# A change to a kernel

A Trainium2 kernel in Tile for eight cores. Each change is traced through the code before it is run; then its result is given, and at the end why.

## The inputs

From the reference program:

~~~python
D_MODEL = 2048
BATCH = 1
SEQ = 256
DEPTH = 1
CHUNK = 64
PLE_DIM = 256
EPS = 1e-6
GLA_HEADS = 4
GLA_DK = D_MODEL // (2 * GLA_HEADS)
GLA_DV = D_MODEL // GLA_HEADS
GLA_LOWRANK = 16
GLA_TAU = 16.0
DN_HEADS = 16
DN_DK = D_MODEL // DN_HEADS
DN_DV = D_MODEL // DN_HEADS
DN_CONV = 4
D_FF = 4 * D_MODEL
GLA_QK = GLA_HEADS * GLA_DK
GLA_V = GLA_HEADS * GLA_DV
DN_QK = DN_HEADS * DN_DK
DN_V = DN_HEADS * DN_DV
DN_QKV = 2 * DN_QK + DN_V
IN_SPLITS = (GLA_QK, GLA_QK, GLA_V, GLA_V, GLA_LOWRANK, DN_QKV, DN_V, DN_HEADS, DN_HEADS, D_MODEL, D_MODEL)
D_IN = 2 * GLA_QK + 2 * GLA_V + GLA_LOWRANK + DN_QKV + DN_V + 2 * DN_HEADS + 2 * D_MODEL
kernel_name = "hybrid_gla_gated_deltanet_block"
_first_inputs = setup_float32
~~~

The reference program's inputs, by name, type and shape, before any split over the cores:

~~~text
x: bfloat16 [1, 256, 2048]
p: bfloat16 [1, 1, 256, 256]
g_mix: bfloat16 [1, 2048]
w_in: bfloat16 [1, 2048, 18480]
gla_w2: bfloat16 [1, 16, 1024]
gla_b: bfloat16 [1, 1024]
gla_norm: bfloat16 [1, 512]
dn_conv: bfloat16 [1, 4, 6144]
dn_a_log: bfloat16 [1, 16]
dn_dt_bias: bfloat16 [1, 16]
dn_norm: bfloat16 [1, 128]
w_out: bfloat16 [1, 2048, 2048]
g_mlp: bfloat16 [1, 2048]
w_up: bfloat16 [1, 2048, 8192]
w_down: bfloat16 [1, 8192, 2048]
g_ple: bfloat16 [1, 2048]
w_ple_gate: bfloat16 [1, 2048, 2048]
w_ple_proj: bfloat16 [1, 256, 2048]
g_final: bfloat16 [2048]
~~~

## The kernel

This version passes the check below. Parts that the changes do not touch are left out, as marked.

~~~python
import numpy as np
import concourse.bass as bass
from concourse import mybir
A = mybir.AluOpType
AF = mybir.ActivationFunctionType
F32 = mybir.dt.float32
F16 = mybir.dt.float16
BF = mybir.dt.bfloat16
AX = ("core_a", "core_b", "hbm")
PAIR = ("core_a", "core_b")
# ... lines 11 to 23 stand in the diff
        "g_ple": (None, AX),
        "g_final": (AX,),
        "dn_a_log": (None, AX),
        "dn_dt_bias": (None, AX),
        "gla_w2": (None, None, PAIR),
# ... lines 29 to 37 left out
        ((i // 32 == j // 32) & (i // 16 != j // 16)).astype(np.float32),
        ((i // 64 == j // 64) & (i // 32 != j // 32)).astype(np.float32),
        (i // 64 != j // 64).astype(np.float32),
    ]
    return np.concatenate(parts, axis=1).astype(np.float16)
# ... lines 43 to 49 stand in the diff
    V, S, G, T = nc.vector, nc.scalar, nc.gpsimd, nc.tensor
    def kt(shape, dt, name):
        return keep.tile(shape, dt, name=name)
    def wt(shape, dt, tag, bufs=None):
        return work.tile(shape, dt, name=tag, tag=tag, bufs=bufs)
    def wslot(shape):
        return wts.tile(shape, BF, name="w", tag="w")
    def big(shape, dt):
        return wts.tile(shape, dt, name="w", tag="w")
    def m2(shape, dt):
        return keep.tile(shape, dt, name="m2", tag="m2", bufs=6)
    def pa(shape=(128, 2, 256), dt=F32):
        return pacc.tile(list(shape), dt, name="acc", tag="acc")
    def ps(shape, dt=F32):
        return psm.tile(list(shape), dt, name="sm", tag="sm")
    S.preload_act_table_set("natural_log_exp_and_others")
    gall = [kt([8, 128], F32, f"gall{b}") for b in range(2)]
# ... lines 67 to 87 stand in the diff
    V.memset(hT[:, 0, 0:1], 0.0)
    for b in range(2):
        nc.sync.dma_start(out=xs[:, b, :], in_=x[b * 128:(b + 1) * 128, :])
    grow = kt([16, 128], BF, "grow")
    S.dma_start(out=grow[:], in_=ins["g_mix"][0].rearrange("(k p) -> k p", p=128))
    glabr = kt([2, 128], BF, "glabr")
    S.dma_start(out=glabr[:], in_=ins["gla_b"][0].rearrange("(k p) -> k p", p=128))
    w2 = kt([16, 256], BF, "w2")
    S.dma_start(out=w2[:], in_=ins["gla_w2"][0])
    dtb = kt([128, 2], BF, "dtb")
    S.dma_start(out=dtb[:], in_=ins["dn_dt_bias"][0:1, :].to_broadcast([128, 2]))
# ... lines 99 to 101 left out
    G.memset(id32[:], 0.0)
    G.affine_select(out=id32[:], in_=id32[:], compare_op=A.not_equal, fill=1.0, base=0, pattern=[[-1, 128]], channel_multiplier=1)
    id16 = kt([128, 128], F16, "id16")
    V.tensor_copy(id16[:], id32[:])
    idb = kt([128, 128], BF, "idb")
    V.tensor_copy(idb[:], id32[:])
    w_in = ins["w_in"][0]
# ... lines 109 to 116 stand in the diff
    def small(shape, name, src, dt=BF, dst=None):
        t = kt(shape, dt, name)
        nc.sync.dma_start(out=t[:], in_=src)
        return t
    crow = kt([12, 256], BF, "crow")
    for part in range(3):
        nc.sync.dma_start(out=crow[part * 4:part * 4 + 4, :], in_=ins["dn_conv"][0][:, bass.ds(pid * 256 + part * 2048, 256)])
    load_w("dk", C_DQ + 2048)
    wsm = kt([128, 16, 48], BF, "wsm")
# ... lines 126 to 136 stand in the diff
    vrow = kt([7, 128], BF, "vrow")
    nc.sync.dma_start(out=vrow[4:6, :],
                      in_=ins["gla_norm"][0:1, bass.ds((pid % 2) * 256, 256)].rearrange("a (k p) -> (a k) p", p=128))
# ... lines 140 to 166 stand in the diff
    V.memset(ones32[:], 1.0)
    epsc = kt([128, 4], F32, "epsc")
    V.memset(epsc[:, 0:1], EPS)
    V.memset(epsc[:, 1:2], 1.0)
    V.memset(epsc[:, 2:3], -0.5 * float(np.log(128.0)))
# ... lines 172 to 174 left out
    pgm = ps([128, 16], BF)
    T.transpose(pgm[:], grow[:], idb[0:16, 0:16])
    gmix = kt([128, 16], F32, "gmix")
    V.tensor_copy(gmix[:], pgm[:])
    junk = [wt([128, 1024], BF, "ke") for i in range(2)]
# ... lines 180 to 182 left out
    for b in range(2):
        S.activation(junk[0][:], xs[:, b, 0:1024], AF.Square, scale=2048.0 ** -0.5, accum_out=ss0[:, b, 0:1])
# ... lines 185 to 188 left out
        for q in range(4):
# ... lines 190 to 193 left out
            hs = slice(b * 128, b * 128 + 128)
# ... lines 195 to 211 left out
    pgb_ = ps([128, 2], BF)
    T.transpose(pgb_[:], glabr[:], idb[0:2, 0:2])
    glab = kt([128, 2], F32, "glab")
    V.tensor_copy(glab[:], pgb_[:])
    P = _Plan({"acc": 4, "mis": 4, "zc": 2, "cv": 2, "f4": 6, "hw": 4, "mm": 3})
    def acc_t(shape):
        return P.tile("acc", lambda: pacc.tile(list(shape), F32, name="acc", tag="acc"))
    def mis_t(shape, dt=F32):
        return P.tile("mis", lambda: psm.tile(list(shape), dt, name="sm", tag="sm"))
    def wk_t(pool, shape, dt=F32):
        n = {"zc": 2, "cv": 2, "f4": 6, "hw": 4}[pool]
        return P.tile(pool, lambda: work.tile(list(shape), dt, name=pool, tag=pool, bufs=n))
    def mm(n, cnt=1, fp32=False):
        return cnt * max(n / 1950.0 * (4 if fp32 else 1), 0.02)
    def ac(n, ps_=False, ap=False):
# ... lines 227 to 233 stand in the diff
        for t in range(2):
            acc = acc_t([128, 256])
            res.append(acc)
            for k0 in range(0, 16, 2):
                def fn(t=t, acc=acc, k0=k0):
                    for k in range(k0, k0 + 2):
                        if rows:
# ... lines 241 to 247 stand in the diff
    for b in range(2):
        def fn(b=b):
            for k in range(16):
                T.matmul(psml()[:, b, :], hT[:, k, b * 128:(b + 1) * 128], wsm[:, k, :], start=(k == 0), stop=(k == 15))
        P.op("T", 0.35, fn, r=["hT"], w=[psml], at=AT_["sm"], boost=30)
    sm = kt([128, 2, 20], F32, "smp")
    def fn():
        V.tensor_copy(sm[:, :, 0:16], psml()[:, :, 0:16])
        V.tensor_copy(sm[:, :, 16:18], psml()[:, :, bass.ds(vpid * 2 + 16, 2)])
        V.tensor_copy(sm[:, :, 18:20], psml()[:, :, bass.ds(vpid * 2 + 32, 2)])
    P.op("V", 0.3, fn, r=[psml], w=["sm"])
# ... lines 259 to 263 left out
    P.op("V", 0.07, lambda: V.tensor_tensor(av[:], sm[:, :, 16:18], dtb[:].unsqueeze(1).to_broadcast([128, 2, 2]), A.add), r=["sm"], w=["av"])
    P.op("V", 0.07, lambda: V.tensor_scalar(be[:], sm[:, :, 18:20], -LIM, None, A.max), r=["sm"], w=["be"])
# ... lines 266 to 269 left out
    P.op("V", 0.07, lambda: V.scalar_tensor_tensor(sp[:], av[:], 0.0, sp[:], A.max, A.add), r=["av"], w=["sp"])
    P.op("V", 0.07, lambda: V.scalar_tensor_tensor(gt[:], sp[:], -1.0, ea[:].unsqueeze(1).to_broadcast([128, 2, 2]), A.mult, A.mult), r=["sp", "ea"], w=["gt"])
# ... lines 272 to 275 left out
    def fn():
        T.matmul(pgc()[:, 0, :], U32[:, 0:128], gt[:, 0, :], start=True, stop=True)
        T.matmul(pgc()[:, 1, :], U32[:, 128:256], gt[:, 0, :], start=True, stop=False)
        T.matmul(pgc()[:, 1, :], U32[:, 0:128], gt[:, 1, :], start=False, stop=True)
    P.op("T", 0.3, fn, r=["gt"], w=[pgc], at=15.5)
    gcol = kt([128, 2, 2], F32, "gcol")
    P.op("V", 0.07, lambda: V.tensor_copy(gcol[:], pgc()[:]), r=[pgc], w=["gcol"])
    E16 = [[kt([128, 256 - 128 * b], F16, f"E{hd}{b}") for b in range(2)] for hd in range(2)]
    for hd in range(2):
        pgb = mis_t([128, 256])
        def fn(hd=hd, pgb=pgb):
            T.matmul(pgb()[:, 0:128], gt[:, 0, hd:hd + 1].to_broadcast([128, 128]), U32[:, 0:128], start=True, stop=True)
            T.matmul(pgb()[:, 128:256], gt[:, 0, hd:hd + 1].to_broadcast([128, 128]), U32[:, 128:256], start=True, stop=False)
            T.matmul(pgb()[:, 128:256], gt[:, 1, hd:hd + 1].to_broadcast([128, 128]), U32[:, 0:128], start=False, stop=True)
# ... lines 290 to 293 left out
            P.op("V", dv(W, ap=True), lambda d=d, W=W, pgb=pgb, b=b, hd=hd: V.tensor_scalar(d()[:, 0:W], pgb()[:, 128 * b:256], gcol[:, b, hd:hd + 1], 0.0, A.subtract, A.min), r=[pgb, "gcol"], w=[d])
            P.op("S", ac(W), lambda d=d, W=W: S.activation(d()[:, 0:W], d()[:, 0:W], AF.Exp), w=[d])
            P.op("G", 0.15 + W * 0.0019, lambda d=d, W=W, b=b, hd=hd: G.tensor_tensor(E16[hd][b][:], d()[:, 0:W], INCL[:, 0:W], A.mult), r=[d], w=[f"E{hd}{b}"], at=15.5)
    lrT = kt([16, 256], F16, "lrT")
    plr = mis_t([16, 256])
    def fn():
        for b in range(2):
            T.transpose(plr()[:, b * 128:(b + 1) * 128], sm[:, b, 0:16], id32[:])
    P.op("T", 0.35, fn, r=["sm"], w=[plr])
    P.op("V", 0.33, lambda: V.tensor_copy(lrT[:], plr()[:]), r=[plr], w=["lrT"])
# ... lines 304 to 313 left out
        P.op("V", dv(256, ap=True), lambda pf=pf, mn=mn, t=t: V.tensor_scalar(mn()[:], pf()[:], glab[:, t:t + 1], 0.0, A.add, A.min), r=[pf], w=[mn])
        P.op("S", ac(256), lambda lg=lg: S.activation(lg()[:], lg()[:], AF.Exp, scale=-1.0), w=[lg])
        P.op("S", ac(256, ap=True), lambda lg=lg: S.activation(lg()[:], lg()[:], AF.Ln, bias=one_ap), w=[lg, "ln"])
        P.op("V", 0.58, lambda lg=lg, mn=mn, t=t: V.tensor_tensor_scan(cum[:, t, :], mn()[:], lg()[:], 0.0, A.add, A.subtract), r=[lg, mn], w=[("cum", t)])
        def fn(t=t):
            V.tensor_scalar(refn[:, t, :, 0], mid[:, t, :, 31], -1.0 / 16, None, A.mult)
            V.tensor_scalar(refn[:, t, :, 1], mid[:, t, :, 31], 1.0 / 16, None, A.mult)
        P.op("V", 0.2, fn, r=[("cum", t)], w=[("refn", t)])
        def fn(t=t):
            for n in range(4):
                S.activation(qe[t]()[:, n * 64:(n + 1) * 64], cum[:, t, n * 64:(n + 1) * 64], AF.Exp, bias=refn[:, t, n, 0:1], scale=1.0 / 16)
# ... lines 325 to 329 left out
            def fn(t=t):
                V.memset(zc[t]()[:, 0:3], 0.0)
# ... lines 332 to 335 left out
                P.op("V", dv(256, ap=True), lambda t=t, tap=tap: V.scalar_tensor_tensor(c[t]()[:], zc[t]()[:, tap:tap + 256], cw[:, t, part * 4 + tap:part * 4 + tap + 1], c[t]()[:], A.mult, A.add), r=[zc[t]], w=[c[t]])
# ... lines 337 to 344 left out
    for hd in range(2):
        e = wk_t("f4", [128, 256])
        c = ck[hd]
        P.op("V", dv(256, True), lambda e=e, c=c: V.tensor_scalar(e()[:], c()[:], -LIM, None, A.max), r=[c], w=[e])
# ... lines 349 to 351 left out
        P.op("V", dv(256), lambda e=e, c=c, hd=hd: V.tensor_tensor(kf[:, hd, :], c()[:], e()[:], A.mult), r=[e, c], w=[("kf", hd)])
# ... lines 353 to 355 left out
        def fn(pks=pks, ksq=ksq):
            for b in range(2):
                T.matmul(pks()[:, b:b + 1], ksq()[:, b * 128:(b + 1) * 128], onesb[:, 0:1], start=True, stop=True)
# ... lines 359 to 361 left out
        P.op("V", 0.07, lambda hd=hd: V.tensor_tensor(wk[:, :, hd], rk[:, :, hd], be[:, :, hd], A.mult), r=[("rk", hd), "be"], w=[("wk", hd)])
        P.op("V", 0.07, lambda hd=hd: V.tensor_scalar(nrk[:, :, hd], rk[:, :, hd], -1.0, None, A.mult), r=[("rk", hd)], w=[("nrk", hd)])
        pbw = mis_t([128, 256])
        def fn(pbw=pbw, hd=hd):
            for b in range(2):
                T.matmul(pbw()[:, b * 128:(b + 1) * 128], wk[:, b, hd:hd + 1].to_broadcast([128, 128]), id16[:], start=True, stop=True)
        P.op("T", mm(128, 2), fn, r=[("wk", hd)], w=[pbw])
        P.op("V", dv(256), lambda pbw=pbw, hd=hd: V.tensor_tensor(kb[:, hd, :], kf[:, hd, :], pbw()[:], A.mult), r=[pbw, ("kf", hd)], w=[("kb", hd)])
# ... lines 370 to 373 left out
            P.op("V", dv(W, ap=True), lambda pk=pk, b=b, hd=hd, W=W: V.scalar_tensor_tensor(NT[b][:, hd, :], pk()[:, 0:W], nrk[:, b, hd:hd + 1], E16[hd][b][:], A.mult, A.mult), r=[pk, ("nrk", hd), f"E{hd}{b}"], w=[(f"NT{b}", hd)])
# ... lines 375 to 381 left out
        def fn():
            for hd in range(2):
                T.matmul(p()[:, hd, 0, :], l0(hd), r0_(hd), start=True, stop=True)
                T.matmul(p()[:, hd, 1, :], l1(hd), r1_(hd), start=True, stop=True)
# ... lines 386 to 393 left out
        P.op("V", dv(256, True), lambda Pm=Pm, b=b: V.tensor_tensor(Pm()[:, :, 1, :], NT[b][:, :, 0:128], BD16.unsqueeze(1).to_broadcast([128, 2, 128]), A.mult), r=[f"NT{b}"], w=[(Pm, 1)])
        pt = mis_t([128, 2, 128], F16)
        def fn(pt=pt, Pm=Pm):
            for hd in range(2):
                T.transpose(pt()[:, hd, :], Pm()[:, hd, 1, :], id16[:])
# ... lines 399 to 401 left out
            P.op("G", 0.62, lambda b=b, l=l: G.tensor_tensor(OFFT[b][l][:], NT[b][:, :, 0:128], OFFM[l].unsqueeze(1).to_broadcast([128, 2, 128]), A.mult), r=[f"NT{b}"], w=[f"off{b}{l}"])
        P.op("V", dv(512, True), lambda Pm=Pm, X=X: V.tensor_tensor(X()[:], Pm()[:], I4, A.add), r=[Pm], w=[X])
# ... lines 404 to 415 left out
                P.op("V", dv(512), lambda X2=X2, X=X, px=px: V.tensor_tensor(X2()[:], px()[:], X()[:], A.add), r=[px, X], w=[X2])
                st[b][1] = X2
    for l in range(3):
        for b in range(2):
            X = st[b][1]
            py = mis_t([128, 2, 128])
            def fn(py=py, X=X, b=b, l=l):
                for hd in range(2):
                    T.matmul(py()[:, hd, :], OFFT[b][l][:, hd, :], X()[:, hd, 0, :], start=True, stop=True)
# ... lines 425 to 430 left out
                P.op("V", dv(512), lambda X2=X2, X=X, px=px: V.tensor_tensor(X2()[:], px()[:], X()[:], A.add), r=[px, X], w=[X2])
# ... lines 432 to 434 left out
                def fn(px=px, Y=Y, X=X):
                    for hd in range(2):
                        T.matmul(px()[:, hd, :], Y()[:, hd, :], X()[:, hd, 1, :], start=True, stop=True)
                P.op("T", mm(128, 2), fn, r=[X, Y], w=[px])
                XI = kt([128, 2, 128], F16, f"XI{b}")
                P.op("V", dv(256), lambda XI=XI, px=px, X=X: V.tensor_tensor(XI[:], px()[:], X()[:, :, 1, :], A.add), r=[px, X], w=[f"XI{b}"])
# ... lines 441 to 444 left out
        P.op("V", dv(256), lambda: V.scalar_tensor_tensor(out[:, t, :], e()[:], 1.0, c()[:], A.add, A.mult), r=[e, c], w=[(key, t)])
# ... lines 446 to 450 left out
    for hd in range(2):
# ... lines 452 to 457 left out
            P.op("V", dv(W, ap=True), lambda pq=pq, b=b, hd=hd, W=W: V.scalar_tensor_tensor(PT[b][:, hd, :], pq()[:, 0:W], rk[:, b, hd:hd + 1], E16[hd][b][:], A.mult, A.mult), r=[pq, ("rk", hd), f"E{hd}{b}"], w=[(f"PT{b}", hd)])
# ... lines 459 to 462 left out
    for hd in range(2):
        silu2(cv_[hd], vf, "vf", hd)
        pvr = mis_t([128, 2, 128], F16)
        def fn(hd=hd, pvr=pvr):
            for b in range(2):
                T.transpose(pvr()[:, b, :], vf[:, hd, b * 128:(b + 1) * 128], id16[:])
# ... lines 469 to 474 left out
    P.op("V", 0.07, lambda: V.tensor_copy(vcol[:], pv()[:]), r=[pv], w=["vcol"])
    gmlp, gple, glan, dnn = vcol[:, 0:2], vcol[:, 2:4], vcol[:, 4:6], vcol[:, 6:7]
    gmx = kt([128, 2], F32, "gmx")
    nn = kt([128, 3], F32, "nn")
    P.op("V", 0.75, lambda: V.tensor_reduce(gmx[:, 0:1], nrm[:], axis=mybir.AxisListType.X, op=A.max, apply_absolute_value=True), w=["gmx"], at=37.0)
    def fn():
        V.tensor_scalar(gmx[:, 0:1], gmx[:, 0:1], 1e-30, None, A.max)
        V.reciprocal(gmx[:, 1:2], gmx[:, 0:1])
        V.tensor_scalar(nn[:, 0:2], glan, gmx[:, 1:2], 0.25, A.mult, A.mult)
        V.tensor_scalar(nn[:, 2:3], dnn, gmx[:, 1:2], 0.25, A.mult, A.mult)
# ... lines 485 to 495 left out
        P.op("V", dv(256), lambda t=t: V.scalar_tensor_tensor(qin[:, t, :], qkl[t][:, bass.ds(vq, 1), :].rearrange("p o f -> p (o f)"), 1.0 / 16, qe[t]()[:], A.mult, A.mult), r=["qkl", qe[t]], w=[("qin", t)])
        P.op("V", 0.2, lambda t=t: V.tensor_copy(gks[:, t, :], qkl[t][:, bass.ds(vq + 1, 1), :].rearrange("p o f -> p (o f)")), r=["qkl"], w=[("gks", t)])
# ... lines 498 to 503 left out
            P.op("V", dv(W), lambda ke=ke, n=n, t=t, W=W: V.tensor_tensor(kin[n][:, t, :], ke()[:, 0:W], gks[:, t, 0:W], A.mult), r=[ke, ("gks", t)], w=[(f"kin{n}", t)])
    agv = proj("gv", rows=True)
    gv = kt([128, 2, 256], F16, "gv")
# ... lines 507 to 514 left out
            def fn(psc=psc, n=n, b=b, r=r):
                for t in range(2):
                    T.matmul(psc()[0:r, :], kin[n][:, t, b * 128:b * 128 + r], qin[:, t, n * 64:(n + 1) * 64], start=(t == 0), stop=(t == 1))
# ... lines 518 to 521 left out
                P.op("V", 0.14, lambda psc=psc, n=n, b=b, r=r: V.tensor_tensor(AT[0:r, b, n * 64:(n + 1) * 64], psc()[0:r, :], U32[0:r, (n % 2) * 64:(n % 2) * 64 + 64], A.mult), r=[psc], w=[("AT", n)])
# ... lines 523 to 526 left out
    for h in range(2):
        hs = slice(h * 128, h * 128 + 128)
        pog = mis_t([128, 2, 128])
        def fn(pog=pog, h=h, hs=hs):
            for t in range(2):
                for b in range(h + 1):
                    T.matmul(pog()[:, t, :], gv[:, b, t * 128:(t + 1) * 128], AT[:, b, hs], start=(b == 0), stop=(b == h))
        P.op("T", mm(128, 2 * (h + 1)), fn, r=["gv"] + [("AT", n) for n in range(2 * h, 2 * h + 2)], w=[pog])
        gsq = wk_t("hw", [128, 2, 128], BF)
        P.op("S", ac(256, True), lambda gsq=gsq, pog=pog: S.activation(gsq()[:], pog()[:], AF.Square), r=[pog], w=[gsq])
        P.op("V", dv(256), lambda pog=pog, hs=hs: V.tensor_copy(og[:, :, hs], pog()[:]), r=[pog], w=[("og", h)])
        pgs = mis_t([1, 128])
        def fn(pgs=pgs, gsq=gsq):
            for t in range(2):
                T.matmul(pgs()[:], onesb[:, 0:1], gsq()[:, t, :], start=(t == 0), stop=(t == 1))
# ... lines 542 to 548 stand in the diff
        P.op("V", 0.07, lambda rg=rg, pgn=pgn: V.tensor_scalar(rg[:], pgn()[:], 1.0 / 512, EPS, A.mult, A.add), r=[pgn], w=[f"rg{h}"])
        P.op("G", 0.5, lambda rg=rg: G.tensor_tensor(rg[:], rg[:], epsc[:, 3:4], A.pow), w=[f"rg{h}"])
        prg = mis_t([128, 128])
        P.op("T", 0.27, lambda rg=rg, prg=prg: T.matmul(prg()[:], rg[:].to_broadcast([128, 128]), id32[:], start=True, stop=True), r=[f"rg{h}"], w=[prg])
        for t in range(2):
            P.op("V", 0.26, lambda t=t, hs=hs, prg=prg: V.scalar_tensor_tensor(og[:, t, hs], og[:, t, hs], nn[:, t:t + 1], prg()[:], A.mult, A.mult), r=[prg, "nn"], w=[("og", h)])
    vn = [kt([128, 2, 128], F16, f"vn{b}") for b in range(2)]
    rhs2 = kt([128, 2, 128], F16, "rhs2")
    def pair(out, l, r_, rd):
        def fn():
            for hd in range(2):
                T.matmul(out()[:, hd, :], l(hd), r_(hd), start=True, stop=True)
        P.op("T", mm(128, 2), fn, r=rd, w=[out])
    p1, p2, p3 = (mis_t([128, 2, 128]) for _ in range(3))
    pair(p1, lambda hd: XT[0][:, hd, :], lambda hd: vr[:, hd, 0, :], ["XI0", "vr"])
    P.op("V", dv(256), lambda: V.tensor_copy(vn[0][:], p1()[:]), r=[p1], w=["vn0"])
    pair(p2, lambda hd: NT[0][:, hd, 128:256], lambda hd: vn[0][:, hd, :], ["NT0", "vn0"])
    P.op("V", dv(256), lambda: V.tensor_tensor(rhs2[:], p2()[:], vr[:, :, 1, :], A.add), r=[p2, "vr"], w=["rhs2"])
    pair(p3, lambda hd: XT[1][:, hd, :], lambda hd: rhs2[:, hd, :], ["XI1", "rhs2"])
    P.op("V", dv(256), lambda: V.tensor_copy(vn[1][:], p3()[:]), r=[p3], w=["vn1"])
    for h in range(2):
        hs = slice(h * 128, h * 128 + 128)
        pod = mis_t([128, 2, 128])
        def fn(pod=pod, h=h, hs=hs):
            for hd in range(2):
                T.matmul(pod()[:, hd, :], vn[0][:, hd, :], PT[0][:, hd, hs], start=True, stop=(h == 0))
                if h:
                    T.matmul(pod()[:, hd, :], vn[1][:, hd, :], PT[1][:, hd, :], start=False, stop=True)
# ... lines 577 to 581 left out
        def fn(pn=pn, osq=osq, hs=hs):
            for hd in range(2):
                T.matmul(pn()[:, hd:hd + 1], osq()[:, hd, :], onesb[:, 0:1], start=True, stop=False)
                T.matmul(pn()[:, hd:hd + 1], qsq[:, hd, hs], onesb[:, 0:1], start=False, stop=True)
        P.op("T", 0.08, fn, r=[osq, "qsq"], w=[pn])
        rd = kt([128, 2], F32, f"rd{h}")
        P.op("V", 0.07, lambda rd=rd, pn=pn: V.tensor_scalar(rd[:], pn()[:], 128.0 * EPS * EPS, None, A.add), r=[pn], w=[f"rd{h}"])
        P.op("G", 0.67, lambda rd=rd: G.tensor_tensor(rd[:], rd[:], epsc[:, 3:4].to_broadcast([128, 2]), A.pow), w=[f"rd{h}"])
        prd = mis_t([128, 2, 128])
        def fn(prd=prd, rd=rd):
            for hd in range(2):
                T.matmul(prd()[:, hd, :], rd[:, hd:hd + 1].to_broadcast([128, 128]), id32[:], start=True, stop=True)
        P.op("T", 0.53, fn, r=[f"rd{h}"], w=[prd])
        P.op("V", dv(256, ap=True), lambda prd=prd, hs=hs: V.scalar_tensor_tensor(od[:, :, hs], od[:, :, hs], nn[:, 2:3], prd()[:], A.mult, A.mult), r=[prd, "nn"], w=[("od", h)])
    mx = [kt([128, 2, 128], F16, f"mx{h}") for h in range(2)]
    for h in range(2):
        hs = slice(h * 128, h * 128 + 128)
        terms = []
        for sname, gname, o, ok in (("z", "gb", od, "od"), ("gg", "ga", og, "og")):
            accs = []
            for name in (sname, gname):
                acc = acc_t([128, 2, 128])
                accs.append(acc)
                w = wtile[name]
                for t in range(2):
                    for k0 in range(0, 16, 4):
# ... lines 608 to 614 stand in the diff
            P.op("V", dv(256), lambda e2=e2, p=accs[0], m_=m_: V.scalar_tensor_tensor(m_()[:], e2()[:], 1.0, p()[:], A.add, A.mult), r=[e2, accs[0]], w=[m_])
            P.op("V", dv(256), lambda m_=m_, o=o, hs=hs: V.tensor_tensor(m_()[:], m_()[:], o[:, :, hs], A.mult), r=[(ok, h)], w=[m_])
            P.op("S", ac(256, True), lambda e1=e1, p=accs[1]: S.activation(e1()[:], p()[:], AF.Tanh, scale=0.5), r=[accs[1], "ln"], w=[e1])
            P.op("V", dv(256), lambda e1=e1, m_=m_: V.scalar_tensor_tensor(m_()[:], e1()[:], 1.0, m_()[:], A.add, A.mult), r=[e1], w=[m_])
            terms.append(m_)
        P.op("V", dv(256), lambda a=terms[0], b=terms[1], h=h: V.tensor_tensor(mx[h][:], a()[:], b()[:], A.add), r=terms, w=[f"mx{h}"])
        P.op("G", 0.1, lambda h=h: send((mall[h], mx[h][:].rearrange("p t s -> p (t s)"), "R p f -> S p R f", "repeat"))(), r=[f"mx{h}"], w=[f"mall{h}", "send"], boost=5 - 5 * h, after=2.5)
    xoT = kt([128, 2, 256], BF, "xoT")
    xog = m2([128, 2, 256], F32)
    V.memset(xog[:, 0, 0:1], 0.0)
    gg2 = kt([128, 2], F32, "gg2")
    P.op("V", 0.07, lambda: V.tensor_scalar(gg2[:], gmlp, gmx[:, 0:1], None, A.mult), r=["vcol", "nn"], w=["gg2"])
    for t in range(2):
        px = mis_t([128, 256], BF)
        def fn(t=t, px=px):
            for b in range(2):
                T.transpose(px()[:, b * 128:(b + 1) * 128], xo[:, b, t * 128:(t + 1) * 128], idb[:])
        P.op("T", mm(128, 2), fn, w=[px], at=44.0)
# ... lines 633 to 635 left out
    for t in range(2):
        px = mis_t([128, 256], BF)
        def fn(t=t, px=px):
            for b in range(2):
                T.transpose(px()[:, b * 128:(b + 1) * 128], pp[:, b, t * 128:(t + 1) * 128], idb[:])
        P.op("T", mm(128, 2), fn, w=[px], at=48.0)
        P.op("S", ac(256, True), lambda t=t, px=px: S.copy(ppT[:, t, :], px()[:]), r=[px], w=[("ppT", t)])
# ... lines 643 to 646 left out
    for b in range(2):
        px = mis_t([128, 256])
        def fn(b=b, px=px):
            for k in range(2):
                T.matmul(px()[:], ppT[:, k, b * 128:(b + 1) * 128], wpj[:, k, :], start=(k == 0), stop=(k == 1))
        P.op("T", mm(256, 2), fn, r=["ppT"], w=[px], at=52.0)
        P.op("S", ac(256, True), lambda b=b, px=px: S.activation(prj[:, b, :], px()[:], AF.Copy, scale=0.5), r=[px], w=[("prj", b)])
        P.op("G", 0.75, lambda b=b: G.tensor_tensor(prg_[:, b, :], prj[:, b, :], gfb[:], A.mult), r=[("prj", b)], w=[("prg", b)], at=75.0)
    x2 = m2([128, 2, 256], F32)
    x2g = m2([128, 2, 256], F32)
    x3 = m2([128, 2, 256], F32)
# ... lines 658 to 670 stand in the diff
        pss = mis_t([1, 128])
        def fn():
            for t in range(2):
                T.matmul(pss()[:], onesb[:, 0:1], sq()[:, t, :], start=(t == 0), stop=(t == 1))
# ... lines 675 to 681 stand in the diff
        for t in range(2):
            for k0 in range(0, 16, 4):
                def fn(t=t, k0=k0, pw=pw, h=h):
# ... lines 685 to 702 stand in the diff
        P.op("T", 0.05, lambda h=h, prc=prc: T.matmul(prc()[:], s2[h][:], ones32[:, 0:1], start=True, stop=True), r=[f"s2{h}"], w=[prc])
        P.op("V", 0.07, lambda r2c=r2c, prc=prc: V.tensor_scalar(r2c[:], prc()[:], 1.0 / 2048, EPS, A.mult, A.add), r=[prc], w=[f"r2c{h}"])
        P.op("G", 0.5, lambda r2c=r2c: G.tensor_tensor(r2c[:], r2c[:], epsc[:, 3:4], A.pow), w=[f"r2c{h}"])
        pr2 = mis_t([128, 128])
        P.op("T", 0.27, lambda r2c=r2c, pr2=pr2: T.matmul(pr2()[:], r2c[:].to_broadcast([128, 128]), id32[:], start=True, stop=True), r=[f"r2c{h}"], w=[pr2])
        P.op("V", 0.2, lambda h=h, pr2=pr2: V.tensor_copy(r2[h][:], pr2()[:]), r=[pr2], w=[f"r2{h}"])
        for m in range(4):
            pu = acc_t([128, 2, 128])
            for t in range(2):
                for k0 in range(0, 16, 4):
# ... lines 713 to 749 stand in the diff
            for t in range(2):
                T.transpose(px()[:, t * 128:(t + 1) * 128], x3[:, t, hs], id32[:])
        P.op("T", 0.37, fn, r=[("x3", h)], w=[px])
        P.op("V", dv(256), lambda h=h, px=px: V.tensor_tensor(x3r[h][:], px()[:], prj[:, h, :], A.add), r=[px, ("prj", h)], w=[f"x3r{h}"])
        P.op("V", dv(256), lambda h=h: V.tensor_tensor(x3g[h][:], x3r[h][:], gfb[:], A.mult), r=[f"x3r{h}"], w=[f"x3g{h}"])
        pr3 = mis_t([128, 1])
        r3 = kt([128, 1], F32, f"r3{h}")
        P.op("T", 0.05, lambda h=h, pr3=pr3: T.matmul(pr3()[:], s3[h][:], ones32[:, 0:1], start=True, stop=True), r=[f"s3{h}"], w=[pr3])
        P.op("V", 0.07, lambda r3=r3, pr3=pr3: V.tensor_scalar(r3[:], pr3()[:], 4.0 / 2048, 4.0 * EPS, A.mult, A.add), r=[pr3], w=[f"r3{h}"])
        P.op("G", 0.5, lambda r3=r3: G.tensor_tensor(r3[:], r3[:], epsc[:, 3:4], A.pow), w=[f"r3{h}"])
        pgt = acc_t([128, 256])
# ... lines 761 to 768 stand in the diff
            dum = kt([128, 1], F32, "dum")
            P.op("S", 1.4, lambda: S.activation(dum[:], epsc[:, 1:2], AF.Ln), r=[e], w=["dum"], boost=-2)
        fin = kt([128, 256], BF, f"fin{h}")
        fss = kt([128, 1], F32, f"fss{h}")
# ... lines 773 to 783 stand in the diff
            P.op("S", 0.19, lambda r4=r4: S.activation(r4[:], r4[:], AF.Ln, bias=eps_ap, scale=1.0 / 2048), r=["dum"], w=[f"r4{h}"])
            P.op("S", 0.1, lambda r4=r4: S.activation(r4[:], r4[:], AF.Exp, scale=-0.5), w=[f"r4{h}"])
        else:
            P.op("V", 0.07, lambda r4=r4: V.tensor_scalar(r4[:], r4[:], 1.0 / 2048, EPS, A.mult, A.add), w=[f"r4{h}"])
# ... lines 788 to 799 stand in the diff
class _Tile:
    def __init__(self, pool, make):
        self.pool, self.make, self.obj, self.left, self.live = pool, make, None, 0, False
    def __call__(self):
        if self.obj is None:
            self.obj = self.make()
# ... lines 806 to 808 left out
class _Plan:
    def __init__(self, caps):
        self.caps, self.ops, self.seen, self.known = dict(caps), [], {}, {"hT", "wd0"}
    def tile(self, pool, make):
        return _Tile(pool, make)
    def op(self, eng, dur, fn, r=(), w=(), at=0.0, boost=0.0, after=0.0):
        o = _Op()
        o.eng, o.dur, o.fn, o.at, o.boost, o.after = eng, dur, fn, at, boost, after
        o.preds, o.succs, o.tiles = set(), set(), set()
        for keys, wr in ((r, False), (w, True)):
            for k in keys:
                base, sub = k if isinstance(k, tuple) else (k, None)
                if isinstance(base, _Tile):
                    o.tiles.add(base)
                if not wr and not isinstance(base, _Tile) and base not in self.seen and base not in self.known:
                    raise KeyError(base)
                hist = self.seen.setdefault(base, [])
                for p, psub, pw in hist:
                    if p is not o and (wr or pw) and (sub is None or psub is None or sub == psub):
                        o.preds.add(p)
                hist.append((o, sub, wr))
        for t in o.tiles:
            t.left += 1
        for p in o.preds:
            p.succs.add(o)
        o.idx = len(self.ops)
        self.ops.append(o)
        return o
    def lat(self, p, o):
        return p.after + ((0.0 if p.eng == "T" else 0.08) if p.eng == o.eng else 0.14)
    def run(self, start):
# ... lines 840 to 844 left out
        for o in self.ops:
            o.wait, o.rt = len(o.preds), o.at
# ... lines 847 to 849 left out
        while left:
            best = None
            for e, cand in todo.items():
                for o in cand:
# ... lines 854 to 862 left out
                    key = (round(max(rt, t[e]), 3), -o.prio, o.idx)
                    if best is None or key < best[0]:
                        best = (key, o, rt)
            _, o, rt = best
# ... lines 867 to 893 left out
~~~

## The check

Each version is built for the chip and then run in the instruction-level simulator with its race detector on. The run must end, and the outputs must be finite and agree with the reference within bounds. A version can fail by a data race, a semaphore race, a deadlock, NaN or inf, wrong values, a read of memory that it has not written, or a refusal by the build. The simulator fills memory that was never written with NaN and refuses most reads of bytes that still belong to an earlier tile. Tile gives a tile its slot at its first write; tiles of one tag take their slots in the order in which the code first writes them, while other ready work may be reordered; a deadlock over slots is found when the kernel is built.

## Change 1, to the kernel above

~~~diff
--- before.py
+++ after.py
@@ -11,13 +11,15 @@
 GROUPS = [list(range(8))]
 EPS = 1e-6
 LIM = 40.0
+BOOST = {"g": 30}
+NEARLY = 1
 C_GQ, C_GK, C_GV, C_GG, C_LR = 0, 1024, 2048, 4096, 6144
 C_DQ, C_DZ, C_DA, C_DB, C_GA, C_GB = 6160, 12304, 14352, 14368, 14384, 16432
 def input_shard_spec():
     return {
         "w_out": (None, None, AX),
         "w_up": (None, None, AX),
-        "w_down": (None, AX, None),
+        "w_down": (None, None, AX),
         "w_ple_gate": (None, None, AX),
         "w_ple_proj": (None, None, AX),
         "g_mlp": (None, AX),
@@ -43,7 +45,7 @@
 def kernel(tc, ins, outs):
     nc = tc.nc
     with tc.sbuf_pool(name="keep", bufs=1) as keep, tc.sbuf_pool(name="work", bufs=2) as work, \
-            tc.sbuf_pool(name="wts", bufs=10) as wts, \
+            tc.sbuf_pool(name="wts", bufs=7) as wts, \
             tc.psum_pool(name="pacc", bufs=4) as pacc, tc.psum_pool(name="psm", bufs=4) as psm:
         _body(tc, nc, ins, outs, keep, work, wts, pacc, psm)
 def _body(tc, nc, ins, outs, keep, work, wts, pacc, psm):
@@ -67,21 +69,22 @@
     landa = [kt([128, 8, 256], BF, f"landa{b}") for b in range(2)]
     landb = [kt([128, 8, 256], BF, f"landb{b}") for b in range(2)]
     mall = [t[:].bitcast(F16) for t in landa]
-    yr = fall = landa
+    fall = landa
+    ul = [kt([128, 16, 256], BF, f"ul{m}") for m in range(4)]
     a2 = a3 = landb
     s2 = [kt([8, 128], F32, f"s2{b}") for b in range(2)]
     s3 = [kt([8, 128], F32, f"s3{b}") for b in range(2)]
     fsa = [kt([128, 8, 1], F32, f"fsa{b}") for b in range(2)]
-    outs_all = [t[:] for l in (gall, landa, landb, s2, s3, fsa) for t in l]
-    ctx = tc.collective(replica_groups=GROUPS, shared_outs=outs_all, sems=19)
+    outs_all = [t[:] for l in (gall, landa, landb, s2, s3, fsa, ul) for t in l]
+    ctx = tc.collective(replica_groups=GROUPS, shared_outs=outs_all, sems=26)
     cc = ctx.__enter__()
     sem_i = iter(cc.sems)
     def send(*items, **kw):
         sem = next(sem_i)
         tot = 0
         for dst, src, pat, kind in items:
-            tot += cc.remote_dma_broadcast_einops(dst[:], src, remote_sem=sem, **{kind: pat})
-        return lambda: cc.wait_inc(sem, tot, acquire=[i[0][:] for i in items])
+            tot += cc.remote_dma_broadcast_einops(dst, src, remote_sem=sem, **{kind: pat})
+        return lambda: cc.wait_inc(sem, tot, acquire=[i[0] for i in items])
     x = ins["x"][0]
     xs = big([128, 2, 2048], BF)
     hT = big([128, 16, 256], F16)
@@ -109,8 +112,8 @@
     wtile = {}
     def wrows(ap):
         return ap.rearrange("(k p) c -> p k c", p=128)
-    def load_w(name, base, hd=False):
-        t = wslot([128, 16, 256])
+    def load_w(name, base, hd=False, t=None):
+        t = wslot([128, 16, 256]) if t is None else t
         off = (pid // 2) * 256 + (pid % 2) * 1024 + base if hd else pid * 256 + base
         nc.sync.dma_start(out=t[:], in_=wrows(w_in[:, bass.ds(off, 256)]))
         wtile[name] = t
@@ -126,11 +129,11 @@
     nc.sync.dma_start(out=wsm[:, :, 0:16], in_=wrows(w_in[:, C_LR:C_LR + 16]))
     nc.sync.dma_start(out=wsm[:, :, 16:48], in_=wrows(w_in[:, C_DA:C_DA + 32]))
     alog = small([128, 2], "alog", ins["dn_a_log"][0:1, :].to_broadcast([128, 2]))
-    load_w("dq", C_DQ)
+    load_w("g", C_GQ, True)
     ctab = nc.inline_tensor(_const_table())
     c16 = small([128, 768], "c16", ctab[:, :], F16)
+    load_w("dq", C_DQ)
     load_w("dv", C_DQ + 4096)
-    load_w("g", C_GQ, True)
     seltab = nc.inline_tensor(np.array([[1.0 if r // 2 == c // 2 else 0.0 for r in range(8)] for c in range(8)], np.float32), name="seltab")
     selc = small([8, 1], "selc", seltab[bass.ds(pid, 1), :].rearrange("a b -> b a"), F32)
     load_w("gv", C_GV)
@@ -140,27 +143,28 @@
     nc.sync.dma_start(out=vrow[6:7, :], in_=ins["dn_norm"][0:1, :])
     nc.sync.dma_start(out=vrow[0:2, :], in_=ins["g_mlp"][0].rearrange("(k p) -> k p", p=128))
     nc.sync.dma_start(out=vrow[2:4, :], in_=ins["g_ple"][0].rearrange("(k p) -> k p", p=128))
-    load_w("z", C_DZ)
+    load_w("z", C_DZ, t=ul[0])
     nrm = kt([128, 640], BF, "nrm")
     nc.sync.dma_start(out=nrm[:, 0:512], in_=ins["gla_norm"][0:1, :].to_broadcast([128, 512]))
     nc.sync.dma_start(out=nrm[:, 512:640], in_=ins["dn_norm"][0:1, :].to_broadcast([128, 128]))
-    load_w("gb", C_GB)
+    load_w("gb", C_GB, t=ul[1])
     xo = small([128, 2, 256], "xo", x[:, bass.ds(pid * 256, 256)].rearrange("(b p) c -> p b c", p=128))
-    load_w("gg", C_GG)
+    load_w("gg", C_GG, t=ul[2])
     pp = small([128, 2, 256], "pp", ins["p"][0, 0].rearrange("(b p) c -> p b c", p=128))
     wpj = small([128, 2, 256], "wpj", wrows(ins["w_ple_proj"][0]))
-    load_w("ga", C_GA)
+    load_w("ga", C_GA, t=ul[3])
     gfb = small([128, 256], "gfb", ins["g_final"][:].rearrange("(a c) -> a c", a=1).to_broadcast([128, 256]))
     wo = wslot([128, 16, 256])
     nc.sync.dma_start(out=wo[:], in_=wrows(ins["w_out"][0]))
     wu = [wslot([128, 16, 256]) for _ in range(4)]
     for q in range(4):
         nc.sync.dma_start(out=wu[q][:], in_=wrows(ins["w_up"][0][:, q * 256:(q + 1) * 256]))
-    wd = [wslot([128, 8, 512]) for _ in range(4)]
-    wg = wslot([128, 16, 256])
-    late = [(wd[q][:], wrows(ins["w_down"][0][:, q * 512:(q + 1) * 512])) for q in range(4)]
-    late.append((wg[:], wrows(ins["w_ple_gate"][0])))
-    nc.sync.dma_start(out=late[0][0], in_=late[0][1])
+    wdr = ins["w_down"][0].rearrange("(r m j p) c -> m j p r c", r=8, m=4, j=2, p=128)
+    wd = [None] * 4
+    for q in range(NEARLY):
+        wd[q] = wslot([128, 8, 2, 256])
+        for j in range(2):
+            nc.sync.dma_start(out=wd[q][:, :, j, :], in_=wdr[q, j])
     onesb = kt([128, 128], BF, "onesb")
     V.memset(onesb[:], 1.0)
     ones32 = kt([8, 128], F32, "ones32")
@@ -227,7 +231,7 @@
         return (0.05 if ps_ else 0.10) + n * 0.00083 + (0.1 if ap else 0)
     def dv(n, fast=False, ap=False):
         return 0.07 + n * (0.00052 if fast else 0.00104) + (0.06 if ap else 0)
-    AT_ = {"dk": 8.3, "sm": 10.0, "dq": 13.7, "dv": 18.5, "g": 21.7, "gv": 25.0, "z": 28.5, "gb": 32.0, "gg": 35.5, "ga": 39.0}
+    AT_ = {"dk": 9.0, "sm": 10.8, "g": 14.0, "dq": 17.8, "dv": 21.0, "gv": 24.2, "z": 27.4, "gb": 31.2, "gg": 34.8, "ga": 38.8}
     def proj(name, hs=None, rows=False):
         w = wtile[name]
         res = []
@@ -241,7 +245,7 @@
                             T.matmul(acc()[:], hT[:, k, t * 128:(t + 1) * 128], w[:, k, :], start=(k == 0), stop=(k == 15))
                         else:
                             T.matmul(acc()[:], w[:, k, t * 128:(t + 1) * 128], hT[:, k, :], start=(k == 0), stop=(k == 15))
-                P.op("T", mm(256, 2), fn, r=["hT"], w=[acc], at=AT_[name])
+                P.op("T", mm(256, 2), fn, r=["hT"], w=[acc, "pj" + name], at=AT_[name], boost=BOOST.get(name, 0) if k0 == 14 else 0)
         return res
     adk = proj("dk")
     psml = mis_t([128, 2, 48])
@@ -542,7 +546,7 @@
         P.op("T", mm(128, 2), fn, r=[gsq], w=[pgs])
         gss = kt([1, 128], F32, f"gss{h}")
         P.op("V", 0.2, lambda gss=gss, pgs=pgs: V.tensor_copy(gss[:], pgs()[:]), r=[pgs], w=[f"gss{h}"])
-        P.op("G", 0.1, lambda gss=gss, h=h: send((gall[h], gss[:], "R p f -> S (R p) f", "repeat"))(), r=[f"gss{h}"], w=[f"gall{h}", "send"], after=2.2)
+        P.op("G", 0.1, lambda gss=gss, h=h: send((gall[h][:], gss[:], "R p f -> S (R p) f", "repeat"))(), r=[f"gss{h}"], w=[f"gall{h}", "send"], after=2.2)
         pgn = mis_t([128, 1])
         rg = kt([128, 1], F32, f"rg{h}")
         P.op("T", 0.05, lambda h=h, pgn=pgn: T.matmul(pgn()[:], gall[h][:], selc[:], start=True, stop=True), r=[f"gall{h}"], w=[pgn])
@@ -608,7 +612,7 @@
                         def fn(acc=acc, w=w, t=t, k0=k0, hs=hs):
                             for k in range(k0, k0 + 4):
                                 T.matmul(acc()[:, t, :], w[:, k, t * 128:(t + 1) * 128], hT[:, k, hs], start=(k == 0), stop=(k == 15))
-                        P.op("T", mm(128, 4), fn, r=["hT"], w=[acc], at=AT_[name], boost=0)
+                        P.op("T", mm(128, 4), fn, r=["hT"], w=[acc, "gseq"], at=AT_[name])
             e2, e1 = wk_t("f4", [128, 2, 128]), wk_t("f4", [128, 2, 128])
             m_ = P.tile("mm", lambda: work.tile([128, 2, 128], F32, name="mm", tag="mm", bufs=3))
             P.op("S", ac(256, True), lambda e2=e2, p=accs[0]: S.activation(e2()[:], p()[:], AF.Tanh, scale=0.5), r=[accs[0], "ln"], w=[e2])
@@ -658,13 +662,13 @@
     x4 = [kt([128, 256], F32, f"x4{b}") for b in range(2)]
     r2 = [kt([128, 128], F32, f"r2{h}") for h in range(2)]
     paid = {}
-    def gather_rows(src, cols, add, akey, hs, dst, dsum, nm, h, dkey):
+    def gather_rows(src, tiles, cols, add, akey, hs, dst, nm, h, dkey):
         pay = kt([128, 2, 128], BF, f"pay{nm}{h}")
         for t in range(2):
             def fn(t=t):
-                paid[nm, h] = V.scalar_tensor_tensor(pay[:, t, :], src()[:, t, :], cols[:, t:t + 1], add[:, t, hs], A.mult, A.add)
-            P.op("V", dv(128, ap=True), fn, r=[src, akey], w=[(f"pay{nm}{h}", t)], boost=3)
-        P.op("G", 0.1, lambda: send((dst, pay[:].rearrange("p t s -> p (t s)"), "R p f -> S p R f", "repeat"))(), r=[f"pay{nm}{h}"], w=[dkey, "send"], after=2.3)
+                paid[nm, h] = V.scalar_tensor_tensor(pay[:, t, :], src[t](), cols[:, t:t + 1], add[:, t, hs], A.mult, A.add)
+            P.op("V", dv(128, ap=True), fn, r=[tiles[t], akey], w=[(f"pay{nm}{h}", t)], boost=3)
+        P.op("G", 0.1, lambda: send((dst[:], pay[:].rearrange("p t s -> p (t s)"), "R p f -> S p R f", "repeat"))(), r=[f"pay{nm}{h}"], w=[dkey, "send"], after=2.3)
     def sum_rows(xt, xkey, hs, dsum, nm, h, dkey):
         sq = wk_t("hw", [128, 2, 128], BF)
         P.op("S", ac(256), lambda: S.activation(sq()[:], xt[:, :, hs], AF.Square), r=[xkey], w=[sq])
@@ -675,7 +679,7 @@
         P.op("T", mm(128, 2), fn, r=[sq], w=[pss])
         ssr = kt([1, 128], F32, f"ssr{nm}{h}")
         P.op("V", 0.2, lambda: V.tensor_copy(ssr[:], pss()[:]), r=[pss], w=[f"ssr{nm}{h}"])
-        P.op("G", 0.1, lambda: send((dsum, ssr[:], "R p f -> S (R p) f", "repeat"))(), r=[f"ssr{nm}{h}"], w=[dkey, "send"], after=2.0)
+        P.op("G", 0.1, lambda: send((dsum[:], ssr[:], "R p f -> S (R p) f", "repeat"))(), r=[f"ssr{nm}{h}"], w=[dkey, "send"], after=2.0)
     for h in range(2):
         hs = slice(h * 128, h * 128 + 128)
         pw = acc_t([128, 2, 128])
@@ -685,18 +689,30 @@
                     for k in range(k0, k0 + 4):
                         T.matmul(pw()[:, t, :], wo[:, k, t * 128:(t + 1) * 128], mall[h][:, k // 2, (k % 2) * 128:(k % 2) * 128 + 128], start=(k == 0), stop=(k == 15))
                 P.op("T", mm(128, 4), fn, r=[f"mall{h}"], w=[pw])
-        gather_rows(pw, gg2, xog, "xog", hs, a2[h], s2[h], "b", h, f"a2{h}")
+        gather_rows([lambda t=t, pw=pw: pw()[:, t, :] for t in range(2)], [pw, pw], gg2, xog, "xog", hs, a2[h], "b", h, f"a2{h}")
         P.op("V", dv(256, ap=True), lambda hs=hs, pw=pw: V.scalar_tensor_tensor(x2[:, :, hs], pw()[:], gmx[:, 0:1], xoT[:, :, hs], A.mult, A.add), r=[pw, "xoT", "gg2", "kin2", "kin3"], w=[("x2", h)])
         sum_rows(x2, ("x2", h), hs, s2[h], "b", h, f"s2{h}")
         for t in range(2):
             P.op("V", 0.2, lambda t=t, hs=hs: V.tensor_scalar(x2g[:, t, hs], x2[:, t, hs], gple[:, t:t + 1], None, A.mult), r=[("x2", h), "mx1"], w=[("x2g", h)], boost=-20)
-    for i, (dst, src) in enumerate(late[1:]):
-        def fn(dst=dst, src=src):
-            d_ = nc.sync.dma_start(out=dst, in_=src)
-            tc.add_manual_dep(d_.ins, paid["b", 1].ins.name, mybir.DependencyInfo(mybir.DependencyClass.Sync, mybir.DependencyReason.DATA), reason="exchange first")
-        P.op("P", 0.5, fn, r=["payb1"], w=["SP", f"wd{i + 1}"], after=5.0 + 3.2 * i)
+    wgl = []
+    def late_load(make, src, key, i):
+        def fn():
+            t = make()
+            for o_, i_ in ([(t[:], src)] if key == "wg" else [(t[:, :, j, :], src[j]) for j in range(2)]):
+                d_ = nc.sync.dma_start(out=o_, in_=i_)
+                tc.add_manual_dep(d_.ins, paid["b", 1].ins.name, mybir.DependencyInfo(mybir.DependencyClass.Sync, mybir.DependencyReason.DATA), reason="exchange first")
+        P.op("P", 0.5, fn, r=["payb1"], w=["SP", key], after=5.0 + 3.2 * i)
+    def mk(q):
+        def make():
+            wd[q] = wslot([128, 8, 2, 256])
+            return wd[q]
+        return make
+    for q in range(NEARLY, 4):
+        late_load(mk(q), wdr[q], f"wd{q}", q - NEARLY)
+    def mkg():
+        wgl.append(wslot([128, 16, 256]))
+        return wgl[0]
     u = [wt([128, 8, 128], BF, "u") for h in range(2)]
-    yp_ = big([128, 2, 8, 256], BF)
     for h in range(2):
         prc = mis_t([128, 1])
         r2c = kt([128, 1], F32, f"r2c{h}")
@@ -713,37 +729,35 @@
                     def fn(t=t, k0=k0, pu=pu, h=h, m=m):
                         for k in range(k0, k0 + 4):
                             T.matmul(pu()[:, t, :], wu[m][:, k, t * 128:(t + 1) * 128], a2[h][:, k // 2, (k % 2) * 128:(k % 2) * 128 + 128], start=(k == 0), stop=(k == 15))
-                    P.op("T", mm(128, 4), fn, r=[f"a2{h}"], w=[pu])
+                    P.op("T", mm(128, 4), fn, r=[f"a2{h}"], w=[pu, "useq"])
             tr = P.tile("mm", lambda: work.tile([128, 2, 128], F32, name="mm", tag="mm", bufs=3))
             P.op("V", dv(256), lambda tr=tr, pu=pu, h=h: V.scalar_tensor_tensor(tr()[:], pu()[:], 0.0, r2[h][:].unsqueeze(1).to_broadcast([128, 2, 128]), A.max, A.mult), r=[pu, f"r2{h}"], w=[tr])
             P.op("S", ac(256), lambda tr=tr, h=h, m=m: S.activation(u[h][:, m * 2:m * 2 + 2, :], tr()[:], AF.Square), r=[tr], w=[(f"u{h}", m)])
-    for h in range(2):
-        for d in range(8):
-            py = acc_t([128, 2, 128])
-            for t in range(2):
-                for k0 in range(0, 8, 4):
-                    def fn(t=t, k0=k0, py=py, h=h, d=d):
-                        c = (d % 2) * 256 + t * 128
-                        for k in range(k0, k0 + 4):
-                            T.matmul(py()[:, t, :], wd[d // 2][:, k, c:c + 128], u[h][:, k, :], start=(k == 0), stop=(k == 7))
-                    P.op("T", mm(128, 4), fn, r=[f"u{h}", f"wd{d // 2}"], w=[py])
-            def fn(py=py, h=h, d=d):
-                dst = yp_[:, h, d, :].rearrange("p (t s) -> p t s", t=2)
-                V.tensor_copy(dst, py()[:]) if d % 2 else S.copy(dst, py()[:])
-            P.op("V" if d % 2 else "S", dv(256) if d % 2 else ac(256, True), fn, r=[py], w=[(f"yp{h}", d)])
-        P.op("G", 0.1, lambda h=h: send((yr[h], yp_[:, h, :, :], "R p S f -> S p R f", "rearrange"))(), r=[f"yp{h}"], w=[f"yr{h}", "send"], after=2.2)
+            P.op("G", 0.1, lambda h=h, m=m: send((ul[m][:, h * 8:h * 8 + 8, :], u[h][:, m * 2:m * 2 + 2, :].rearrange("p j s -> p (j s)"), "R p f -> S p R f", "repeat"))(), r=[(f"u{h}", m)], w=[f"ul{h}{m}", "send"], after=2.6)
+    late_load(mkg, wrows(ins["w_ple_gate"][0]), "wg", 4 - NEARLY)
     x3r = [kt([128, 256], F32, f"x3r{b}") for b in range(2)]
     x3g = [kt([128, 256], F32, f"x3g{b}") for b in range(2)]
-    ot_ = big([128, 2, 2048], BF)
+    otl = []
+    def ot_(h, c0, c1):
+        if not otl:
+            otl.append(big([128, 2, 2048], BF))
+        return otl[0][:, h, c0 * 256:c1 * 256]
     for h in range(2):
         hs = slice(h * 128, h * 128 + 128)
-        py = mis_t([128, 2, 128])
-        def fn(h=h, py=py):
-            for r in range(8):
-                T.matmul(py()[:].rearrange("p t s -> p (t s)"), idb[:], yr[h][:, r, :], start=(r == 0), stop=(r == 7))
-        P.op("T", mm(256, 8), fn, r=[f"yr{h}"], w=[py], boost=5)
-        gather_rows(py, gple, x2g, ("x2g", h), hs, a3[h], s3[h], "c", h, f"a3{h}")
-        P.op("V", dv(256), lambda hs=hs, py=py: V.tensor_tensor(x3[:, :, hs], py()[:], x2[:, :, hs], A.add), r=[py, ("x2", h)], w=[("x3", h)])
+        py = []
+        for t in range(2):
+            p_ = acc_t([128, 128])
+            py.append(p_)
+            for m in range(4):
+                for r0_ in range(0, 8, 2):
+                    def fn(h=h, t=t, m=m, r0_=r0_, p_=p_):
+                        for r in range(r0_, r0_ + 2):
+                            for j in range(2):
+                                T.matmul(p_()[:], wd[m][:, r, j, t * 128:t * 128 + 128], ul[m][:, h * 8 + r, j * 128:j * 128 + 128], start=(m + r + j == 0), stop=(m + r + j == 11))
+                    P.op("T", mm(128, 4), fn, r=[f"ul{h}{m}", f"wd{m}"], w=[p_, "dseq"])
+        gather_rows([lambda t=t: py[t]()[:] for t in range(2)], py, gple, x2g, ("x2g", h), hs, a3[h], "c", h, f"a3{h}")
+        for t in range(2):
+            P.op("V", dv(128), lambda hs=hs, p_=py[t], t=t: V.tensor_tensor(x3[:, t, hs], p_()[:], x2[:, t, hs], A.add), r=[py[t], ("x2", h)], w=[("x3", h)])
         sum_rows(x3, ("x3", h), hs, s3[h], "c", h, f"s3{h}")
         px = mis_t([128, 256])
         def fn(hs=hs, px=px):
@@ -761,8 +775,8 @@
         for k0 in range(0, 16, 2):
             def fn(h=h, pgt=pgt, k0=k0):
                 for k in range(k0, k0 + 2):
-                    T.matmul(pgt()[:], a3[h][:, k // 2, (k % 2) * 128:(k % 2) * 128 + 128], wg[:, k, :], start=(k == 0), stop=(k == 15))
-            P.op("T", mm(256, 2), fn, r=[f"a3{h}", "wd4"], w=[pgt])
+                    T.matmul(pgt()[:], a3[h][:, k // 2, (k % 2) * 128:(k % 2) * 128 + 128], wgl[0][:, k, :], start=(k == 0), stop=(k == 15))
+            P.op("T", mm(256, 2), fn, r=[f"a3{h}", "wg"], w=[pgt])
         e = wk_t("f4", [128, 256])
         P.op("S", 0.36, lambda e=e, pgt=pgt, r3=r3: S.activation(e()[:], pgt()[:], AF.Tanh, scale=r3[:]), r=[pgt, f"r3{h}"], w=[e])
         if h:
@@ -773,11 +787,11 @@
         f1, f2 = wk_t("f4", [128, 256]), wk_t("f4", [128, 256])
         P.op("V", dv(256), lambda e=e, f1=f1, h=h: V.tensor_tensor(f1()[:], e()[:], prg_[:, h, :], A.mult), r=[e, ("prg", h)], w=[f1], boost=3)
         P.op("V", dv(256), lambda fin=fin, f1=f1, h=h: V.tensor_tensor(fin[:], f1()[:], x3g[h][:], A.add), r=[f1, f"x3g{h}"], w=[f"fin{h}"], boost=3)
-        P.op("G", 0.1, lambda fin=fin, h=h: send((fall[h], fin[:], "R p f -> S p R f", "repeat"))(), r=[f"fin{h}"], w=[f"fall{h}", "send"], after=2.3)
+        P.op("G", 0.1, lambda fin=fin, h=h: send((fall[h][:], fin[:], "R p f -> S p R f", "repeat"))(), r=[f"fin{h}"], w=[f"fall{h}", "send"], after=2.3)
         P.op("V", dv(256), lambda e=e, f2=f2, h=h: V.tensor_tensor(f2()[:], e()[:], prj[:, h, :], A.mult), r=[e, ("prj", h)], w=[f2])
         P.op("V", dv(256), lambda f2=f2, h=h: V.tensor_tensor(x4[h][:], f2()[:], x3r[h][:], A.add), r=[f2, f"x3r{h}"], w=[f"x4{h}"])
         P.op("V", 0.4, lambda f2=f2, h=h, fss=fss: V.scalar_tensor_tensor(f2()[:], x4[h][:], 1.0, x4[h][:], A.mult, A.mult, accum_out=fss[:]), r=[f"x4{h}"], w=[f2, f"fss{h}"])
-        P.op("G", 0.1, lambda fss=fss, h=h: send((fsa[h], fss[:], "R p f -> S p R f", "repeat"))(), r=[f"fss{h}"], w=[f"fsa{h}", "send"], after=2.0)
+        P.op("G", 0.1, lambda fss=fss, h=h: send((fsa[h][:], fss[:], "R p f -> S p R f", "repeat"))(), r=[f"fss{h}"], w=[f"fsa{h}", "send"], after=2.0)
         r4 = kt([128, 1], F32, f"r4{h}")
         P.op("V", 0.08, lambda r4=r4, h=h: V.tensor_reduce(r4[:], fsa[h][:].rearrange("p r o -> p (r o)"), axis=mybir.AxisListType.X, op=A.add), r=[f"fsa{h}"], w=[f"r4{h}"])
         if h:
@@ -788,12 +802,12 @@
             P.op("G", 0.5, lambda r4=r4: G.tensor_tensor(r4[:], r4[:], epsc[:, 3:4], A.pow), w=[f"r4{h}"])
         for q, (c0, c1) in enumerate(((0, 6), (6, 8))):
             src = fall[h][:, c0:c1, :].rearrange("p r c -> p (r c)")
-            dst = ot_[:, h, c0 * 256:c1 * 256]
+            dst = lambda h=h, c0=c0, c1=c1: ot_(h, c0, c1)
             if q == 0:
-                P.op("V", 0.5, lambda dst=dst, src=src, r4=r4: V.tensor_scalar(dst, src, r4[:], None, A.mult), r=[f"r4{h}", f"fall{h}"], w=[("ot", (h, q))])
+                P.op("V", 0.5, lambda dst=dst, src=src, r4=r4: V.tensor_scalar(dst(), src, r4[:], None, A.mult), r=[f"r4{h}", f"fall{h}"], w=[("ot", (h, q))])
             else:
-                P.op("S", 0.6, lambda dst=dst, src=src, r4=r4: S.activation(dst, src, AF.Copy, scale=r4[:]), r=[f"r4{h}", f"fall{h}"], w=[("ot", (h, q))])
-            P.op("P", 0.6, lambda dst=dst, h=h, c0=c0, c1=c1: nc.sync.dma_start(out=outs[0][0, h * 128:(h + 1) * 128, c0 * 256:c1 * 256], in_=dst), r=[("ot", (h, q))], w=["SP"])
+                P.op("S", 0.6, lambda dst=dst, src=src, r4=r4: S.activation(dst(), src, AF.Copy, scale=r4[:]), r=[f"r4{h}", f"fall{h}"], w=[("ot", (h, q))])
+            P.op("P", 0.6, lambda dst=dst, h=h, c0=c0, c1=c1: nc.sync.dma_start(out=outs[0][0, h * 128:(h + 1) * 128, c0 * 256:c1 * 256], in_=dst()), r=[("ot", (h, q))], w=["SP"])
     with tc.manual_schedule(engines={T.engine, S.engine, V.engine, G.engine, nc.sync.engine}):
         P.run({"T": 10.9, "S": 12.0, "V": 11.8, "G": 8.0, "P": 20.0})
     ctx.__exit__(None, None, None)
~~~

### Trace

1. The diff in order.
 - Constants `BOOST`, `NEARLY = 1`; `w_down` sharded on its last axis.
 - Pool `wts`: `bufs` 10 to 7.
 - `yr` is gone; `ul`, four [128, 16, 256] BF tiles in `keep`, are added to `shared_outs`; `sems` 19 to 26.
 - `send` takes access patterns, without adding `[:]`.
 - `load_w` takes `t`; `g` moves ahead of `dq`; `z`, `gb`, `gg`, `ga` load into `ul[0..3]`.
 - `wd[0]` loads early as [128, 8, 2, 256]; the others load later, as does `wg`.
 - Plan keys `pj*`, `gseq`, `useq`, `dseq`; new `AT_` times.
 - `gather_rows` gets a list of source callables and a list of tiles.
 - u is broadcast into `ul`; `yp_` and its exchange go; the down projection accumulates in PSUM tag `acc`.
 - `ot_` becomes a function that allocates at first use.

2. Semaphores. Printed sends now: gall 2, mall 2, a2 2, s2 2, u 8, a3 2, s3 2, fall 2, fsa 2, which is 24. Before: 18 with `sems=19`. 26 covers the 24 printed, and each send takes its own by `next(sem_i)`. Closed.

3. `send` without `[:]`. `gall[h][:]`, `dst[:]`, `dsum[:]`, `fall[h][:]`, `fsa[h][:]` are now sliced at the calls; `mall[h]` is already `t[:].bitcast(F16)`; the u call passes a slice of `ul[m]`. Shapes for u: the source is [128, 2, 128] flattened to 256 per partition, and the destination takes 8 ranks of 256. They agree.

4. Can a peer write `ul[m]` while this core still reads gate weights there for h = 1? The u send on core A needs `a2[0]` from core B. B's payload for h = 0 has no data link to B's h = 1 gates. However, every send writes the key `"send"`, so B's `mall1` send is ordered before its `a2[0]` send, and both carry engine "G". `mall1` reads `mx1`, which needs all four h = 1 gate projections. The later send on that in-order queue therefore follows B's last read of the weights. The riskiest shared buffer is ordered.

5. Slots of `wts`, 8192 bytes each. The printed first users are hT, xs, dk, g, dq, dv and gv: seven. Then wo, wu0 to wu3 and wd0 want six; xs, dk, g, dq, dv and gv become free without hT. wd1 takes hT's slot after the gates, whose weights are in `ul` and load before wo. wd2 needs wo's slot, wd3 one of wu's, after an h = 1 u matmul. Those matmuls wait for the exchange, not for the SP queue. Could T meet `wd3` in a down matmul before that u matmul? The plan gives wd3 `after` = 5.0 + 3.2 * 2 = 11.4, while h = 1's first u matmul has its input about 2.3 after the payload send, follows h = 0's u matmuls by `useq`, and sits on the longer path. No cycle shows, although the plan's order is partly in unprinted lines.

6. Space: `wts` loses 3 * 8192 = 24576 bytes and `ul` adds 4 * 8192 = 32768, so growth is 8 KiB per partition. The total cannot be formed from the printed lines.

7. Indices of the down projection. `wd[m][:, r, j, t * 128:...]` is K = 128, M = 128; `ul[m][:, h * 8 + r, j * 128:...]` is N = 128. First trip m = r = j = 0 has start; a middle trip m = 2, r = 3, j = 1 sums to 6, neither flag; the last, 3 + 7 + 1 = 11, has stop. Only one combination gives each extreme. The pattern `(r m j p)` has 8 * 4 * 2 * 128 = 8192 rows, matching u channel m * 256 + j * 128 + p on rank r. `dseq` keeps the order within each accumulator, and each accumulator has its own `acc` tile, hence its own bank. Sound.

8. The payload's source. `gather_rows` defers its work: `fn` runs in `P.run` and there calls `src[t]()`. For the wo stage the caller writes `lambda t=t, pw=pw: pw()[:, t, :]`, so `pw` is bound for each h. For the down stage it writes `[lambda t=t: py[t]()[:] for t in range(2)]`. Only `t` is bound. What is `py` when this runs? It is a local of `_body`, rebound by `py = []` in each trip of `for h in range(2)`. `P.run` comes after both trips.

9. By hand. Trip h = 0 makes a list L0 with two tiles, and its callables refer to the variable, not to L0. Trip h = 1 rebinds `py` to L1. At run time the h = 0 payload op evaluates L1[0]() and L1[1](). Its declared reads are `tiles[t]`, evaluated at planning from L0, so the plan schedules it as soon as L0[t]'s matmuls are done. Nothing makes it follow L1's matmuls. The neighbouring `x3` op binds `p_=py[t]` and reads L0 properly.

10. When does it run against L1's first write? `dseq` puts the matmuls as h0 t0, h0 t1, h1 t0, h1 t1; each t holds 16 ops of about 0.26, over 4 units. The h = 0, t = 0 payload is ready 0.14 after h0 t0 ends and has boost 3, so it is emitted during h0 t1. Also, h1's matmuls read `ul1m`, which can only be later. At that point L1[0]`.obj` is None, and `__call__` runs `self.make()`: a fresh `acc` tile that no matmul has written. V then reads it as `in0`. The same holds for t = 1, whose payload comes right after h0 t1, when at best h1 t0 has begun and L1[1] is unwritten.

11. Does anything after step 9 rescue it? A later write does not: the h = 1 matmuls reach these tiles after the V read in the code's order, and Tile gives a tile its slot at its first write, so this read finds a tile with no written contents. Were it to proceed, `a3[0]` would carry the wrong rows to all cores. Lines 806 to 808 of `_Tile` are left out and might raise some other complaint; the printed lines show a read before any write.

12. Remaining places. `wgl[0]` is read inside the deferred function, under key "wg", after its make. `ot_` allocates once, and both quarter writes precede the store that reads them. `dst` binds h, c0 and c1. These close.

13. Weighing. The `ul` reuse, semaphore count and slot order hold on what is printed. The unbound `py` is met on every schedule of step 10, in the first half's payload for the `a3` exchange. It should surface as a read of a PSUM tile that nothing has written, ahead of any comparison of values; a refusal at build or wrong values are the lesser alternatives.

Verdict before the run: it reads memory that it has not written, or goes out of bounds (chance of passing: 4 in 100).

### Result

The version read memory that it had not written, or went out of bounds.

~~~text
concourse.bass_interp.WorkerFailure: Worker process crashed during simulation: 1 (exit code 1), 2 (exit code 1), 3 (exit code 1), 4 (exit code 1), 6 (exit code 1), 7 (exit code 1), 8 (exit code 1)
Worker 1 raised RuntimeError: Attempt to read data for psum tensor acc_1988 (id: 125) accessed memory that's potentially conflicting with
- acc_1885 (line 222, id: 122)
~~~

## Trying a fix

Steps 8 to 10 found this fault. The callable over `py` binds only `t`, so the first half's payload op opens the second half's accumulator: acc_1988, made at line 222 by `acc_t`, is read while its bytes still belong to acc_1885, made at the same line.

~~~diff
--- before.py
+++ after.py
@@ -756,5 +756,5 @@
                                 T.matmul(p_()[:], wd[m][:, r, j, t * 128:t * 128 + 128], ul[m][:, h * 8 + r, j * 128:j * 128 + 128], start=(m + r + j == 0), stop=(m + r + j == 11))
                     P.op("T", mm(128, 4), fn, r=[f"ul{h}{m}", f"wd{m}"], w=[p_, "dseq"])
-        gather_rows([lambda t=t: py[t]()[:] for t in range(2)], py, gple, x2g, ("x2g", h), hs, a3[h], "c", h, f"a3{h}")
+        gather_rows([lambda p_=p_: p_()[:] for p_ in py], py, gple, x2g, ("x2g", h), hs, a3[h], "c", h, f"a3{h}")
         for t in range(2):
             P.op("V", dv(128), lambda hs=hs, p_=py[t], t=t: V.tensor_tensor(x3[:, t, hs], p_()[:], x2[:, t, hs], A.add), r=[py[t], ("x2", h)], w=[("x3", h)])
~~~

Each callable now holds its own tile, the same one that the op declares as its read, so the payload reads a finished accumulator of its own half and no tile is made by a reader. No slot, semaphore or byte is added. What remains is a second fault that the early stop may have hidden: the peers' writes into `ul` over gate weights, or the order of the sends. Chance of passing: 66 in 100.

The patched version passed the check.

The pass confirms that the first half's payload now reads its own accumulators. It also shows that none of the second faults feared in the forecast stops the simulated run; the patched version was not run on a chip. The patch cures the fault: it adds no order and gives up no part of the change. The `wo` stage already binds `pw`, so it needs no mending.

## Why change 1 failed

The deciding rule is Python's: a name that a callable does not bind is looked up when the callable runs, here after both trips of the loop. The simulator then refuses to read bytes that still belong to an earlier tile. Before the change, `gather_rows` received `py` itself as the argument `src`, bound at each call.

On a chip the result would be wrong, by the code: the first half's payload would be built from another tile's bank and sent to every core (not run).

The trace in hindsight. Steps 8 to 10 decided it: the unbound `py`, and the read of an unwritten tile.

Step 12 is loose in "both quarter writes precede the store that reads them": there are two stores per half, and each declares with `r=[("ot", (h, q))]` a read of its own quarter alone. The first store need not follow the other quarter's write, and the accesses remain sound.

Recounted and right: 24 printed sends against `sems=26`, seven first `wts` users, 8 KiB of growth, 8192 rows, 0 and 11 as the end sums.

Steps 5, 6 and 11 leaned on left-out lines. That both versions were built settles the doubts over slots in step 5 and space in step 6.

To carry over. When a loop body builds callables that a scheduler runs after the loop, check that every name rebound per trip, lists included, is bound as a default or argument, and that the tile read is the tile declared as a dependency.
